# Two-layer trunk of gated linear attention, convolution, latent attention and cross-attention

A Trainium2 kernel in Tile, and a series of changes to it. Each change is traced through the code, then its result is given.

The kernel keeps the activations of 1024 tokens transposed, with features on partitions and two column halves of 512, and projects them with split high and low weights in three matmuls per tile. Each layer runs gated linear attention over blocks of 128 tokens, a short convolution, latent attention and a cross-attention over a memory. In the gated part, `gla_front` turns gates into running log decays measured from the middle of each block, and `gla_body` combines masked scores inside a block with a state `Q` carried from block to block. Python generators interleave the two head pairs with gates and convolutions so that the engines overlap. Tile orders the reads and writes of every tile, and tags with fixed slot counts limit how many tiles are live.

## The inputs

The reference program's inputs, by name, type and shape:

~~~text
x: float32 [1, 1024, 1024]
mem: float32 [1, 256, 1024]
positions: int32 [1, 1024]
norm_mix: float32 [2, 1024]
w_in: float32 [2, 1024, 3120]
gla_w_gate: float32 [2, 16, 192]
gla_b_gate: float32 [2, 192]
gla_norm: float32 [2, 96]
conv_w: float32 [2, 3, 256]
mla_q_norm: float32 [2, 256]
mla_w_uq: float32 [2, 256, 576]
mla_kv_norm: float32 [2, 256]
mla_w_ukv: float32 [2, 256, 768]
w_out: float32 [2, 1024, 1024]
norm_xattn: float32 [2, 1024]
norm_mem: float32 [2, 1024]
mem_wq: float32 [2, 1024, 512]
mem_wk: float32 [2, 1024, 512]
mem_wv: float32 [2, 1024, 512]
mem_wo: float32 [2, 512, 1024]
norm_final: float32 [1024]
~~~

## The kernel

This version passes the check below. Parts that the changes do not touch are left out, as marked.

~~~python
import math
from contextlib import ExitStack
import numpy as np
import concourse.bass as bass
import concourse.tile as tile
from concourse import mybir
from concourse._compat import with_exitstack
F32 = mybir.dt.float32
F32R = mybir.dt.float32r
I32 = mybir.dt.int32
U32 = mybir.dt.uint32
AF = mybir.ActivationFunctionType
ALU = mybir.AluOpType
AX = mybir.AxisListType
P = 128
D = 1024
S = 1024
NT = S // P
KT = D // P
DEPTH = 2
MEM = 256
EPS = 1e-6
DK = 48
DV = 96
CH = 64
TAU = 16.0
HEADS = 6
MHEADS = 4
SCALE = 1.0 / math.sqrt(96)
XSCALE = 1.0 / math.sqrt(128)
NWIN = 25
NEG = -1e30
def weave(*gens):
    live = [[g, n, 0.0] for g, n in gens]
    while live:
        for item in list(live):
            item[2] += item[1]
            while item[2] >= 1.0:
                item[2] -= 1.0
                try:
                    next(item[0])
                except StopIteration:
                    live.remove(item)
                    break
def chain(*gens):
    for g in gens:
        yield from g
def run(g):
    for _ in g:
        pass
BUFS = {"s": 64, "p": 9, "pt": 4, "tq": 1}
BANKS = {"mm": 1, "S": 4, "t": 2, "v": 1}
PAIR = {
    "q1": ("t", "mm"), "k1": ("v", "S"), "gv": ("S", "v"), "gg": ("S", "v"), "mg": ("mm", "t"),
    "conv0": ("mm", "S"), "conv1": ("S", "t"), "lat0": ("mm", "S"), "lat1": ("v", "t"),
    "op": ("S", "t"), "xo": ("t", "S"), "xq0": ("S", "t"), "xq": ("mm", "S"), "mk": ("mm", "t"),
    "mv": ("mm", "S"), "fin": ("v", "t"),
}
ON_VECTOR = {
    "win": (3,), "acc": (0, 2), "conv": (0, 2), "gla": (1, 3), "q": (0,), "mla": (0, 2),
    "wk": (0, 2), "wv": (0, 2), "wq": (0, 2),
}
class Trunk:
    def __init__(self, ctx, tc, A, depth=DEPTH, dbg=None):
        self.tc = tc
        self.nc = tc.nc
        self.A = A
        self.depth = depth
        self.dbg = dbg or {}
        self.cp = ctx.enter_context(tc.tile_pool(name="cp", bufs=1))
        self.sp = ctx.enter_context(tc.tile_pool(name="sp", bufs=1))
        self.wp = ctx.enter_context(tc.tile_pool(name="wp", bufs=1))
        self.mp = ctx.enter_context(tc.tile_pool(name="mp", bufs=1))
        self.dp = ctx.enter_context(tc.tile_pool(name="dp", bufs=1, space=bass.MemoryType.DRAM))
        self.pp = ctx.enter_context(tc.tile_pool(name="pp", bufs=1, space=bass.MemoryType.PSUM))
    def g(self, name, dtype=F32, tag="s", shape=None):
        return self.sp.tile(shape or [P, 512], dtype, tag=tag, bufs=BUFS[tag], name=name)
    def g2(self, name, dtype=F32, tag="s"):
        return [self.g(f"{name}_{c}", dtype, tag) for c in range(2)]
    def parts(self, name):
        return self.g2(name + "_h", F32R), self.g2(name + "_l", F32R)
    def psum(self, tag, name, shape=None):
        return self.pp.tile(shape or [P, 512], F32, tag=tag, bufs=BANKS[tag], name=name)
    def small(self, name, n=4):
        return self.mp.tile([P, n], F32, tag="small", bufs=16, name=name)
    def wraw(self, ap, shape, name):
        raw = self.wp.tile(shape, F32, tag="wr", bufs=2, name=name + "_r")
        self.nc.sync.dma_start(raw, ap)
        return raw
    def wsplit(self, raw, shape, name, eng=None, pin=False):
        hi = self.wp.tile(shape, F32R, tag="w", bufs=6, name=name + "_h")
        lo = self.wp.tile(shape, F32R, tag="w", bufs=6, name=name + "_l")
        ins = self.nc.scalar.copy(hi, raw)
        if pin:
            self.tc.keep_in_program_order(ins)
        n = shape[1]
        step = max(1, n // 2)
        for a in range(0, n, step):
            b = slice(a, a + step)
            self.sub(eng or self.nc.gpsimd, lo[:, b], raw[:, b], hi[:, b])
        return hi, lo
    def wload(self, ap, shape, name, eng=None):
        return self.wsplit(self.wraw(ap, shape, name), shape, name, eng)
    def wtile(self, ap, name, k=KT, eng=None):
        hi, lo = self.wload(ap.rearrange("p (k c) -> p k c", k=k), [P, k, ap.shape[1] // k], name, eng)
        return lambda kk: (hi[:, kk, :], lo[:, kk, :])
    def pick(self, what, n):
        return self.nc.vector if n % 4 in ON_VECTOR[what] else self.nc.gpsimd
    def sub(self, eng, lo, src, hi):
        eng.tensor_tensor(lo, src, hi.bitcast(F32), op=ALU.subtract)
    def mul(self, eng, out, a, b):
        eng.tensor_tensor(out, a, b, op=ALU.mult)
    def split(self, hi, lo, src, g=None, eng=None):
        nc = self.nc
        eng = eng or nc.vector
        if g is None:
            nc.scalar.copy(hi, src)
            self.sub(eng, lo, src, hi)
        else:
            nc.scalar.activation(hi, src, AF.Copy, scale=g)
            nc.vector.scalar_tensor_tensor(lo, src, g, hi.bitcast(F32), op0=ALU.mult, op1=ALU.subtract)
    def setup(self):
        nc, A, cp = self.nc, self.A, self.cp
        nc.scalar.preload_act_table_set("natural_log_exp_and_others")
        self.ident = cp.tile([P, P], F32, name="ident")
        nc.sync.dma_start(self.ident, A["c_ident"])
        one = self.g("one", tag="pt", shape=[P, P])
        nc.vector.memset(one, 1.0)
        self.ones = cp.tile([P, P], F32R, name="ones")
        nc.vector.tensor_copy(self.ones, one)
        self.eps = cp.tile([P, 1], F32, name="eps")
        nc.vector.memset(self.eps, EPS)
        self.gains = cp.tile([P, A["gains"].shape[1]], F32, name="gains")
        nc.sync.dma_start(self.gains, A["gains"])
    def setup2(self):
        nc, A, cp = self.nc, self.A, self.cp
        self.tri = cp.tile([P, P], F32, name="tri")
        nc.sync.dma_start(self.tri, A["c_tri"])
        self.gmask = cp.tile([P, P], F32, name="gmask")
        nc.sync.dma_start(self.gmask, A["c_gmask"])
        cm = self.g("cmaskr", tag="pt", shape=[P, 256])
        nc.sync.dma_start(cm, A["c_cmask"])
        self.cmask = cp.tile([P, 256], mybir.dt.bfloat16, name="cmask")
        nc.vector.tensor_copy(self.cmask, cm)
        dup = self.g("dupr", tag="pt", shape=[P, P])
        nc.sync.dma_start(dup, A["c_dup"])
        self.dup = cp.tile([P, P], F32R, name="dup")
        nc.vector.tensor_copy(self.dup, dup)
        self.atb = []
        for i in range(2):
            a = cp.tile([P, 2 * P], F32, name=f"atb{i}")
            nc.gpsimd.memset(a, 0.0)
            self.atb.append(a)
        self.atn = 0
    def gain(self, l, what, i=0):
        off = GOFF[(l, what)] + i
        return self.gains[:, off : off + 1]
    def rope_args(self):
        nc, A, cp = self.nc, self.A, self.cp
        self.te = cp.tile([P, S], F32, name="te")
        self.to = cp.tile([P, S], F32, name="to")
        posi = self.g("posi", I32, "p")
        for c in range(2):
            nc.sync.dma_start(
                posi[64 * c : 64 * c + 64], A["positions"][:, c * 512 : c * 512 + 512].broadcast_to([64, 512])
            )
        e = nc.vector
        ang = self.g("ang", tag="p")
        nc.vector.tensor_copy(ang, posi)
        o = GOFF["rope"]
        invf, ca, cb, cc = (self.gains[:, o + i : o + i + 1] for i in range(4))
        e.tensor_scalar(ang, ang, invf, 1.0, op0=ALU.mult, op1=ALU.mult)
        n = self.g("ropen", tag="p")
        magic = 1.5 * 2.0**23
        for inv, pieces in RED:
            e.tensor_scalar(n, ang, inv, magic, op0=ALU.mult, op1=ALU.add)
            e.tensor_scalar(n, n, -magic, 1.0, op0=ALU.add, op1=ALU.mult)
            for c in pieces:
                e.scalar_tensor_tensor(ang, n, -c, ang, op0=ALU.mult, op1=ALU.add)
        nc.scalar.activation(n, ang, AF.Abs)
        e.tensor_scalar(ang, ang, cb, cc, op0=ALU.mult, op1=ALU.add)
        e.scalar_tensor_tensor(ang, n, ca, ang, op0=ALU.mult, op1=ALU.add)
        pi = float(np.float32(math.pi))
        if pi > math.pi:
            pi = float(np.nextafter(np.float32(pi), np.float32(0)))
        e.tensor_scalar(ang, ang, pi, -pi, op0=ALU.min, op1=ALU.max)
        e.memset(self.te[0:64], 1.0)
        e.memset(self.to[64:128], 1.0)
        self.ang = ang
    def rope_tables(self):
        nc = self.nc
        for c in range(2):
            cs = slice(c * 512, c * 512 + 512)
            src = self.ang[64 * c : 64 * c + 64]
            nc.scalar.activation(self.te[64:128, cs], src, AF.Sin)
            nc.scalar.activation(self.to[0:64, cs], src, AF.Sin)
        ins = nc.scalar.preload_act_table_set("natural_log_exp_and_others")
        self.tc.keep_in_program_order(ins)
    def rstd_half(self, acc, out, n, name, scale=None, tag="mm"):
        nc = self.nc
        ps = self.psum(tag, f"{name}_ms")
        hi, lo = self.g(f"{name}_ah", F32R, "pt"), self.g(f"{name}_al", F32R, "pt")
        self.split(hi, lo, acc)
        nc.tensor.matmul(ps, self.ones, hi, start=True, stop=False)
        nc.tensor.matmul(ps, self.ones, lo, start=False, stop=True)
        nc.scalar.activation(out, ps, AF.Ln, scale=1.0 / n, bias=self.eps)
        nc.scalar.activation(out, out, AF.Exp, scale=-0.5)
        if scale is not None:
            nc.vector.tensor_scalar(out, out, scale, None, op0=ALU.mult)
    def begin_stream(self, l, what):
        self.xn = []
        self.acc = None
        self.norm_of = (l, what)
    def absorb(self, m, ht, c, name, src=None, acc_eng=None, tag="pt"):
        nc = self.nc
        l, what = self.norm_of
# ... lines 217 to 234 left out
    def mm3(self, ps, a, b, first, last, **k):
        nc = self.nc
        nc.tensor.matmul(ps, a[0], b[0], start=first, stop=False, **k)
        nc.tensor.matmul(ps, a[0], b[1], start=False, stop=False, **k)
        nc.tensor.matmul(ps, a[1], b[0], start=False, stop=last, **k)
    def proj(self, ps, w, xs, c):
        n = len(xs)
        for k in range(n):
            xh, xl = xs[k]
            self.mm3(ps, w(k), (xh[c], xl[c]), k == 0, k == n - 1)
    def prelude(self):
        nc, A = self.nc, self.A
        self.hd = [[self.dp.tile([P, 512], F32, name=f"hd{m}_{c}") for c in range(2)] for m in range(KT)]
        xt = [None] * NT
        def load(c, f):
            for t in range(4 * c, 4 * c + 4):
                if f == 0:
                    xt[t] = [None, None]
                xt[t][f] = self.g(f"x{t}_{f}")
                nc.sync.dma_start(xt[t][f], A["x"][t * P : (t + 1) * P, f * 512 : f * 512 + 512])
        shape = [P, KT, P]
        def first(i):
            return self.wraw(A["w_in"][0, i].rearrange("p (k c) -> p k c", k=KT), shape, f"win0_{i}")
        def split(i):
            hi, lo = self.wsplit(raws[i], shape, f"win0_{i}", pin=True)
            self.first.append(lambda k: (hi[:, k, :], lo[:, k, :]))
# ... lines 261 to 268 left out
        for c in range(2):
            for m in range(KT):
# ... lines 271 to 279 left out
                while len(late) > 3:
                    self.absorb(*late.pop(0), "h0", acc_eng=nc.gpsimd, tag="s")
                if c == 0 and m in (1, 5, 7):
                    split(len(self.first))
        while late:
            self.absorb(*late.pop(0), "h0", acc_eng=nc.gpsimd, tag="s")
    def mem_prelude(self):
        nc, A = self.nc, self.A
        self.memd = [self.dp.tile([P, 2, MEM], F32, name=f"memd{g}") for g in range(4)]
        ms = []
        for t in range(2):
            s = self.g2(f"mem{t}")
            r = self.small(f"memr{t}", 2)
            for f in range(2):
                nc.sync.dma_start(s[f], A["mem"][t * P : (t + 1) * P, f * 512 : f * 512 + 512])
                sq = self.g(f"memsq{t}_{f}", tag="pt")
                nc.scalar.activation(sq, s[f], AF.Square, accum_out=r[:, f : f + 1])
            nc.vector.tensor_tensor(r[:, 0:1], r[:, 0:1], r[:, 1:2], op=ALU.add)
            nc.scalar.activation(r[:, 0:1], r[:, 0:1], AF.Ln, scale=1.0 / D, bias=self.eps)
            nc.scalar.activation(r[:, 0:1], r[:, 0:1], AF.Exp, scale=-0.5)
            for f in range(2):
                nc.vector.tensor_scalar(s[f], s[f], r[:, 0:1], None, op0=ALU.mult)
            ms.append(s)
            yield
        for g in range(4):
            ps = self.psum("t", f"memt_{g}")
            for j in range(2):
                k = 2 * g + j
                for t in range(2):
                    nc.tensor.transpose(
                        ps[:, j * MEM + t * P : j * MEM + (t + 1) * P],
                        ms[t][k // 4][:, (k % 4) * P : (k % 4 + 1) * P], self.ident,
                    )
            mt = self.g(f"memT{g}", tag="pt")
            nc.vector.tensor_copy(mt, ps)
            nc.sync.dma_start(self.memd[g].rearrange("p k c -> p (k c)"), mt)
            yield
    def win(self, l, i, name, dst, tags=("mm", "S")):
        if l == 0 and i < 3:
            w = self.first[i]
        else:
            w = self.wtile(self.A["w_in"][l, i], f"win{l}_{i}", eng=self.pick("win", i))
        for c in range(2):
            ps = self.psum(tags[c], f"{name}_ps{c}")
            self.proj(ps, w, self.x1, c)
            self.nc.vector.tensor_tensor(dst(c), ps, self.R[c], op=ALU.mult)
            yield
    def silu(self, g, name):
        nc = self.nc
        tmp = self.g(name, tag="pt")
        nc.scalar.activation(tmp, g, AF.Exp, scale=-1.0)
        nc.vector.tensor_scalar(tmp, tmp, 1.0, 1.0, op0=ALU.add, op1=ALU.mult)
        for a in range(0, 512, 128):
            nc.vector.reciprocal(tmp[:, a : a + 128], tmp[:, a : a + 128])
        self.mul(nc.gpsimd, g, g, tmp)
    def gate(self, l, i, dram, name):
        gs = []
        def dst(c):
            gs.append(self.g(f"{name}_{c}", tag="pt"))
            return gs[-1]
        n = 0
        for _ in self.win(l, i, name, dst, PAIR[name[:2]]):
            self.silu(gs[n], f"{name}s_{n}")
            self.nc.sync.dma_start(dram[n], gs[n])
            n += 1
            yield
    def in_q(self, l, p, tags=("mm", "S")):
        self.gq[p] = self.g2(f"gq{l}_{p}")
        yield from self.win(l, 5 * p, f"gq{l}_{p}", lambda c: self.gq[p][c], tags)
    def in_k(self, l, p, tags=("mm", "S")):
        self.gk[p] = self.g2(f"gk{l}_{p}")
        yield from self.win(l, 5 * p + 1, f"gk{l}_{p}", lambda c: self.gk[p][c], tags)
    def in_v(self, l, f, tags=("mm", "S")):
        self.vf[f] = self.g2(f"vf{l}_{f}")
        yield from self.win(l, 2 + f, f"gv{l}_{f}", lambda c: self.vf[f][c], tags)
    def v_tokens(self, l):
        nc = self.nc
        for t in range(NT):
            ps = self.psum("t", f"gvt{l}_{t}")
            for f in range(3):
                nc.tensor.transpose(
                    ps[:, f * P : (f + 1) * P], self.vf[f][t // 4][:, (t % 4) * P : (t % 4 + 1) * P], self.ident
                )
            self.gv[t] = self.g(f"gv{l}_{t}", shape=[P, 384])
            nc.scalar.copy(self.gv[t], ps[:, :384])
            if t % 2 == 1:
                yield
    def gla_front(self, l, p):
        nc = self.nc
        bias = self.gain(l, "gbias", p)
        tot = self.mp.tile([P, 2 * NT], F32, tag="tot", bufs=2, name=f"tot{l}_{p}")
        dec = self.mp.tile([P, NT], F32, tag="dec", bufs=2, name=f"dec{l}_{p}")
        self.dec[p] = dec
        q0 = self.gq[p]
        q1 = self.g2(f"gq1_{l}_{p}")
        for c in range(2):
            a = self.g(f"gla_a{l}_{p}_{c}", tag="p")
            b = self.g(f"gla_b{l}_{p}_{c}", tag="p")
            ps = self.psum("t", f"z{l}_{p}_{c}")
            nc.tensor.matmul(ps, self.wg[:, p, :], self.glr[c][0:80], start=True, stop=True)
            nc.scalar.activation(a, ps, AF.Abs, bias=bias)
            nc.vector.tensor_scalar(b, ps, bias, 0.0, op0=ALU.add, op1=ALU.min)
            nc.scalar.activation(a, a, AF.Exp, scale=-1.0)
            nc.scalar.activation(a, a, AF.Ln, bias=1.0)
            nc.gpsimd.tensor_tensor(b, b, a, op=ALU.subtract)
            for j in (0, 256):
                js = slice(j, j + 256)
                nc.vector.tensor_tensor_scan(a[:, js], self.cmask, b[:, js], 0.0, op0=ALU.mult, op1=ALU.add)
            tc8 = tot[:, 8 * c : 8 * c + 8]
            nc.vector.tensor_copy(tc8, a.rearrange("p (n c) -> p n c", c=CH)[:, :, CH - 1])
            first = a.rearrange("p (t n c) -> p t n c", n=2, c=CH)[:, :, 0]
            nc.vector.tensor_tensor(
                first, first, tc8.rearrange("p (t n) -> p t n", n=2)[:, :, 0:1].broadcast_to([P, 4, CH]),
                op=ALU.subtract,
            )
            yield
            nc.scalar.activation(b, a, AF.Exp, scale=1.0 / TAU)
            nc.scalar.activation(a, a, AF.Exp, scale=-1.0 / TAU)
            for qd, hs in ((q1, slice(64, 128)), (q0, slice(0, 64))):
                nc.vector.scalar_tensor_tensor(
                    qd[c][hs], q0[c][hs], self.gain(l, "gqs", p)[hs], b[hs], op0=ALU.mult, op1=ALU.mult
                )
            nc.gpsimd.memset(q1[c][0:64], 0.0)
            nc.gpsimd.memset(q0[c][64:128], 0.0)
            self.mul(nc.gpsimd, self.gk[p][c], self.gk[p][c], a)
            yield
        n = NT - 1
        ends = tot[:, 1 : 2 * n + 1].rearrange("p (t n) -> p t n", n=2)[:, :, 0]
        starts = tot[:, 2 : 2 * n + 2].rearrange("p (t n) -> p t n", n=2)[:, :, 0]
        nc.vector.tensor_tensor(dec[:, 0:n], ends, starts, op=ALU.add)
        nc.scalar.activation(dec[:, 0:n], dec[:, 0:n], AF.Exp, scale=1.0 / TAU)
        self.gq[p] = (q0, q1)
    def gla_start(self, l):
        nc = self.nc
        self.dec = [None, None]
        raw = self.g(f"wgr{l}", tag="pt", shape=[80, 2, P])
        nc.sync.dma_start(raw, self.A["w_gate"][l])
        self.wg = self.g(f"wg{l}", F32R, shape=[80, 2, P])
        nc.scalar.copy(self.wg, raw)
        self.sub(nc.vector, self.wg[64:80], raw[64:80], self.wg[64:80])
        self.glr = self.g2(f"glr{l}", F32R)
        for c in range(2):
            z, q = self.glr[c], self.gq[0][c]
            nc.scalar.copy(z[0:80], q[0:80])
            self.sub(nc.vector, z[32:48], q[0:16], z[0:16])
            nc.scalar.copy(z[64:80], q[0:16])
        self.kr = self.g2(f"kr{l}")
        for c in range(2):
            for dst, (q, r) in enumerate(((0, 64), (1, 0), (1, 0), (0, 64))):
                nc.sync.dma_start(self.kr[c][dst * 16 : dst * 16 + 16], self.gq[q][c][r : r + 16])
    def gla_body(self, l, p):
        nc = self.nc
        q, k, dec = self.gq[p], self.gk[p], self.dec[p]
        Q = None
        st = None
        for t in range(NT):
            c = t // 4
            ts = slice((t % 4) * P, (t % 4 + 1) * P)
            if t % 4 == 0:
                ps = self.psum("t", f"kTps{l}_{p}_{t}")
                for j in range(4):
                    nc.tensor.transpose(ps[:, j * P : (j + 1) * P], k[c][:, j * P : (j + 1) * P], self.ident)
                kT = self.g(f"kT{l}_{p}_{t}", shape=[P, 4, P])
                nc.scalar.copy(kT, ps.rearrange("p (j c) -> p j c", j=4))
            gv = self.gv[t]
            pair = slice(2 * p * DV, 2 * (p + 1) * DV)
            at = self.psum("S", f"at{l}_{p}_{t}")
            for h in range(2):
                nc.tensor.matmul(at[:, h * P : (h + 1) * P], k[c][:, ts], q[h][c][:, ts], start=True, stop=True)
            ab = self.atb[self.atn % 2]
            self.atn += 1
            nc.vector.copy_predicated(
                ab.rearrange("p (h c) -> p h c", h=2),
                self.gmask.bitcast(U32).rearrange("p (o c) -> p o c", o=1).broadcast_to([P, 2, P]),
                at[:, : 2 * P].rearrange("p (h c) -> p h c", h=2),
            )
            if t % 2 == 0:
                osb = self.g(f"osb{l}_{p}_{t}", tag="p", shape=[P, 2, 192])
            o = self.psum("v", f"o{l}_{p}_{t}")
            for h in range(2):
                oc = slice(h * DV, (h + 1) * DV)
                nc.tensor.matmul(
                    o[:, oc], ab[:, h * P : (h + 1) * P], gv[:, (2 * p + h) * DV : (2 * p + h + 1) * DV],
                    start=True, stop=st is None, skip_group_check=True,
                )
                if st is not None:
                    nc.tensor.matmul(
                        o[:, oc], q[h][c][:, ts], st[:, oc], start=False, stop=True, skip_group_check=True,
                    )
            if t < NT - 1:
                u = self.psum("S", f"up{l}_{p}_{t}")
                nc.tensor.matmul(u[:, 0:192], kT[:, t % 4, :], gv[:, pair], start=True, stop=True)
                if Q is None:
                    Q = self.mp.tile([P, 192], F32, tag="Q", bufs=2, name=f"Q{l}_{p}")
                    nc.vector.tensor_copy(Q, u[:, 0:192])
                else:
                    nc.vector.scalar_tensor_tensor(
                        Q, Q, dec[:, t - 1 : t], u[:, 0:192], op0=ALU.mult, op1=ALU.add
                    )
                st = self.mp.tile([P, 192], F32, tag="st", bufs=3, name=f"st{l}_{p}_{t}")
                nc.scalar.activation(st, Q, AF.Copy, scale=dec[:, t : t + 1])
            nc.scalar.copy(osb[:, t % 2, :], o[:, 0:192])
            if t % 2 == 1:
                sq = self.g(f"osq{l}_{p}_{t}", tag="p", shape=[P, 2, 192])
                self.mul(nc.gpsimd, sq, osb, osb)
                ms = self.small(f"oms{l}_{p}_{t}", 4)
                nc.vector.tensor_reduce(ms, sq.rearrange("p t (h d) -> p (t h) d", d=DV), axis=AX.X, op=ALU.add)
                nc.scalar.activation(ms, ms, AF.Ln, scale=1.0 / DV, bias=self.eps)
                nc.scalar.activation(ms, ms, AF.Exp, scale=-0.5)
                for j in range(2):
                    tt = t - 1 + j
                    ov = self.gv[tt][:, 192 * p : 192 * p + 192]
                    nc.vector.tensor_tensor(
                        ov.rearrange("p (h d) -> p h d", d=DV), osb[:, j].rearrange("p (h d) -> p h d", d=DV),
                        ms[:, 2 * j : 2 * j + 2].rearrange("p (a o) -> p a o", o=1).broadcast_to([P, 2, DV]),
                        op=ALU.mult,
                    )
                    nc.sync.dma_start(self.god[tt][:, 192 * p : 192 * p + 192], ov)
                yield
    def gla_mix(self, l):
# ... lines 500 to 506 left out
        for c in range(2):
# ... lines 508 to 511 left out
            for f in range(3):
# ... lines 513 to 516 left out
                nc.sync.dma_start(gt, self.ggd[f][c])
                ps = self.psum("t", f"gmps{l}_{f}_{c}")
                for j in range(4):
                    nc.tensor.transpose(ps[:, j * P : (j + 1) * P], go[j][:, f * P : (f + 1) * P], self.ident)
                nc.vector.scalar_tensor_tensor(gt, ps, self.gain(l, "gnorm", f), gt, op0=ALU.mult, op1=ALU.mult)
                self.split(hi[c], lo[c], gt, eng=self.pick("gla", f + c))
                yield
    def conv(self, l, j):
        nc = self.nc
        base = 10 + 4 * j
        tags = PAIR[f"conv{j}"]
        u = self.g2(f"cc{l}_{j}")
        y = self.g2(f"cy{l}_{j}")
        self.cy[j] = y
        yield from self.win(l, base, f"cc{l}_{j}", lambda c: u[c], tags)
        tmp = {}
        def dst(name):
            def f(c):
                tmp[c] = self.g(f"{name}{l}_{j}_{c}", tag="pt")
                return tmp[c]
            return f
        w = [self.gain(l, "conv", 2 * k + j) for k in range(3)]
        c = 0
        for _ in self.win(l, base + 1, f"ch{l}_{j}", dst("ch"), tags):
            self.mul(nc.gpsimd, u[c], u[c], tmp[c])
            nc.scalar.activation(y[c], u[c], AF.Copy, scale=w[2])
            for s in (1, 2):
                nc.vector.scalar_tensor_tensor(
                    y[c][:, s:], u[c][:, : 512 - s], w[2 - s], y[c][:, s:], op0=ALU.mult, op1=ALU.add
                )
                if c == 1:
                    nc.vector.scalar_tensor_tensor(
                        y[1][:, :s], u[0][:, 512 - s :], w[2 - s], y[1][:, :s], op0=ALU.mult, op1=ALU.add
                    )
            c += 1
            yield
        c = 0
        for _ in self.win(l, base + 3, f"cg{l}_{j}", dst("cg"), tags):
            self.silu(tmp[c], f"cgs{l}_{j}_{c}")
            self.mul(nc.gpsimd, y[c], y[c], tmp[c])
            c += 1
            yield
        c = 0
        for _ in self.win(l, base + 2, f"cb{l}_{j}", dst("cb"), tags):
            self.mul(nc.gpsimd, y[c], y[c], tmp[c])
            c += 1
            yield
# ... lines 564 to 605 left out
    def mla_w(self, l, i):
        hi, lo = self.wload(
            self.A["w_lat"][l, i].rearrange("p (k c) -> p k c", k=2), [P, 2, 384], f"wlat{l}_{i}"
        )
        return lambda k, a, b: (hi[:, k, a:b], lo[:, k, a:b])
# ... lines 611 to 695 left out
    def mla_tail(self, l, h, ip):
# ... lines 697 to 735 left out
        if hh == 0:
            self.tq = self.mp.tile([P, 256], F32, tag="avt", bufs=2, name=f"avt{l}_{p}_{ip}")
# ... lines 738 to 748 left out
    def mla_pair_begin(self, l, p):
        nc = self.nc
        self.mgp = self.g2(f"mgl{l}_{p}")
        for c in range(2):
            nc.sync.dma_start(self.mgp[c], self.mgd[p][c])
        self.mix[5 + p] = self.parts(f"mix{l}_{5 + p}")
    def mla_qk(self, l, p):
        yield from self.mla_k(l, p)
        for h in (2 * p, 2 * p + 1):
            yield from self.mla_q(l, h)
# ... lines 759 to 790 left out
    def res_in(self, m, name):
        hr = self.g2(f"{name}{m}", tag="p")
        for c in range(2):
            self.nc.sync.dma_start(hr[c], self.hd[m][c])
        return hr
    def out_tile(self, m, w, xs, name, tags):
        nc = self.nc
        hr = self.res_in(m, name + "r")
        for c in range(2):
            ps = self.psum(tags[c], f"{name}_ps{m}_{c}")
            self.proj(ps, w, xs, c)
            nc.vector.tensor_tensor(hr[c], ps, hr[c], op=ALU.add)
            self.absorb(m, hr[c], c, name)
            yield
    def out_proj(self, l):
        self.begin_stream(l, "xattn")
        for m in range(KT):
            w = self.wtile(self.A["w_out"][l, m], f"wout{l}_{m}")
            yield from self.out_tile(m, w, self.mix, f"op{l}", PAIR["op"])
# ... lines 810 to 846 left out
    def x_q(self, l, h):
        nc = self.nc
        w = self.wtile(self.A["w_mem"][l, 8 + h], f"wq{l}_{h}", eng=self.pick("wq", h))
        qs = self.parts(f"xq{l}_{h}")
        self.xq[h] = qs
        for c in range(2):
            ps = self.psum(PAIR["xq" if h else "xq0"][c], f"xqps{l}_{h}_{c}")
            self.proj(ps, w, self.x2, c)
            tq = self.g(f"xtq{l}_{h}_{c}", tag="tq")
            nc.vector.tensor_tensor(tq, ps, self.R[c], op=ALU.mult)
            self.split(qs[0][c], qs[1][c], tq)
            yield
# ... lines 859 to 919 left out
    def x_out(self, l):
        self.begin_stream(l + 1, "mix")
        for m in range(KT):
            if m % 2 == 0:
                hi, lo = self.wload(
                    self.A["w_mem"][l, 12 + m // 2].rearrange("p (k c) -> p k c", k=8), [P, 8, P], f"wo{l}_{m}"
                )
            w = lambda k: (hi[:, (m % 2) * 4 + k, :], lo[:, (m % 2) * 4 + k, :])
            yield from self.out_tile(m, w, self.ot, f"xo{l}", PAIR["xo"])
    def x_final(self, l, out):
# ... lines 930 to 953 left out
        for t in range(NT):
# ... lines 955 to 964 left out
            for ks in (range(3), range(3, 4)) if t == 0 else (range(4),):
                for nh, ps in enumerate(pss):
                    for k in ks:
                        a = tuple(x[c][:, ts] for x in self.ot[k])
                        self.mm3(ps, a, w[nh * 4 + k], False, k == 3, skip_group_check=True)
                if t == 0 and ks[0] == 0:
                    yield
            for nh, ps in enumerate(pss):
                sq = self.g(f"fsq{t}_{nh}", tag="pt")
                nc.scalar.activation(sq, ps, AF.Square, accum_out=r[:, nh : nh + 1])
            nc.vector.tensor_tensor(r[:, 0:1], r[:, 0:1], r[:, 1:2], op=ALU.add)
            nc.scalar.activation(r[:, 0:1], r[:, 0:1], AF.Ln, scale=1.0 / D, bias=self.eps)
            nc.scalar.activation(r[:, 0:1], r[:, 0:1], AF.Exp, scale=-0.5)
            for nh, ps in enumerate(pss):
                y = self.g(f"fh{t}_{nh}", tag="p")
                nc.vector.scalar_tensor_tensor(y, ps, r[:, 0:1], nf[nh], op0=ALU.mult, op1=ALU.mult)
                nc.sync.dma_start(out[t * P : (t + 1) * P, nh * 512 : nh * 512 + 512], y)
            yield
    def dump(self, key):
        if key in self.dbg:
            for m in range(KT):
                for c in range(2):
                    self.nc.sync.dma_start(
                        self.dbg[key][m * P : (m + 1) * P, c * 512 : c * 512 + 512], self.hd[m][c]
                    )
    def dram(self, name, n, shape):
        return [self.dp.tile(shape, F32, name=f"{name}{i}") for i in range(n)]
    def go(self, out):
        tc = self.tc
        self.mgd = [self.dram(f"mgd{i}_", 2, [P, 512]) for i in range(3)]
        self.ggd = [self.dram(f"ggd{i}_", 2, [P, 512]) for i in range(3)]
        self.god = self.dram("god", NT, [P, 384])
        self.yd = [self.dram(f"yd{i}_", 2, [P, 512]) for i in range(2)]
        self.setup()
        self.prelude()
        self.setup2()
        self.layers(out)
    def layers(self, out):
        for l in range(self.depth):
# ... lines 1004 to 1006 left out
            self.gq, self.gk = [None, None], [None, None]
            self.R = self.acc
            for c in range(2):
                self.rstd_half(self.acc[c], self.R[c], D, f"n1_{l}_{c}", tag="t")
            self.vf = [None] * 3
            self.gv = [None] * NT
            head = [self.in_q(l, 0, ("S", "S")), self.in_k(l, 0, ("S", "S")), self.in_v(l, 0, ("mm", "v"))]
            weave(*((g, 1) for g in head))
            run(self.in_q(l, 1, PAIR["q1"]))
            if l == 0:
                run(self.mem_prelude())
            run(self.in_k(l, 1, PAIR["k1"]))
            if l == 0:
                self.rope_args()
            self.gla_start(l)
            values = chain(*(self.in_v(l, f, PAIR["gv"]) for f in (1, 2)))
            weave((values, 0.5), (chain(self.gla_front(l, 0), self.gla_front(l, 1)), 1))
            run(self.v_tokens(l))
            fill = chain(
                *(self.gate(l, 22 + i, self.mgd[i], f"mg{l}_{i}") for i in range(3)),
                *(self.gate(l, 7 + i, self.ggd[i], f"gg{l}_{i}") for i in range(3)),
                self.conv(l, 0),
            )
            bodies = [self.gla_body(l, 0), self.gla_body(l, 1)]
            for _ in range(4):
                for b in bodies:
                    next(b, None)
                    for _ in range(2):
                        next(fill, None)
            for b in bodies:
                run(b)
            run(fill)
            if l == 0:
                self.rope_tables()
            self.kp = [None] * HEADS
            self.qp = [None] * HEADS
            conv = self.conv(l, 1)
            run(self.latent(l, "ckv", 20))
            run(self.latent(l, "cq", 18))
            self.wkn = self.mla_w(l, 2)
            for _ in range(2):
                next(conv)
            run(self.krope(l))
            run(self.mla_k(l, 0))
            run(conv)
            run(self.mla(l))
            run(self.out_proj(l))
            self.dump(f"mix{l}")
            self.x2 = self.xn
            self.R = self.acc
            for c in range(2):
                self.rstd_half(self.acc[c], self.R[c], D, f"n2_{l}_{c}", scale=XSCALE, tag="t")
            self.xq = [None] * MHEADS
            self.ot = [None] * MHEADS
            mem_kv = self.mem_kv(l)
            next(mem_kv)
            run(self.x_q(l, 0))
            run(mem_kv)
            last = l == self.depth - 1 == DEPTH - 1
            out_gen = self.x_final(l, out) if last else self.x_out(l)
            run(self.x_heads(l, out_gen if last else iter(())))
            run(out_gen)
            if not last:
                self.dump(f"xat{l}")
@with_exitstack
def tile_trunk(ctx: ExitStack, tc: tile.TileContext, A, out, depth=DEPTH, dbg=None):
    Trunk(ctx, tc, A, depth, dbg).go(out)
def _gain_layout():
    off, n = {}, 0
    for l in range(DEPTH):
        for what, k in (
            ("mix", 8), ("xattn", 8), ("mem", 8), ("cq", 2), ("ckv", 2),
            ("conv", 6), ("gbias", 2), ("gqs", 2), ("gnorm", 3),
        ):
            off[(l, what)] = n
            n += k
    off["rope"] = n
    n += 4
    return off, n
GOFF, NGAIN = _gain_layout()
def _reduction():
    def pieces(c, bits, count):
        out = []
        for i in range(count - 1):
            e = math.floor(math.log2(c)) - bits + 1
            p = math.floor(c / 2.0**e) * 2.0**e
            out.append(p)
            c -= p
        out.append(float(np.float32(c)))
        return out
# ... lines 1097 to 1103 left out
RED = _reduction()
# ... lines 1105 to 1132 left out
def _take(w, cols):
    cols = np.asarray(cols)
    out = np.zeros((w.shape[0], len(cols)), w.dtype)
    out[:, cols >= 0] = w[:, cols[cols >= 0]]
    return out
def _ktile(w):
    k, n = w.shape
    return w.reshape(k // P, P, n).transpose(1, 0, 2).reshape(P, -1)
def layout(i):
# ... lines 1142 to 1166 left out
    for l in range(DEPTH):
# ... lines 1168 to 1171 left out
        if l < DEPTH - 1:
            for m in range(0, KT, 2):
                b.append(np.concatenate([_ktile(w[:, (m + j) * P : (m + j + 1) * P]) for j in range(2)], axis=1))
        else:
            for nh in range(2):
                for g in range(2):
# ... lines 1178 to 1180 left out
    wg = f("gla_w_gate")
    gp = np.zeros((DEPTH, 80, 2, P), wg.dtype)
    gb = np.zeros((DEPTH, 2, P), wg.dtype)
    for h in range(4):
        r = 64 * (h % 2) + 16
# ... lines 1186 to 1188 left out
    a["w_gate"] = gp
    g = np.zeros((P, NGAIN), np.float32)
    qs = np.zeros((P, 2), np.float32)
    for r in (16, 80):
        qs[r : r + DK] = np.float32(DK**-0.5)
    for l in range(DEPTH):
        def put(what, cols):
            o = GOFF[(l, what)]
            g[:, o : o + cols.shape[1]] = cols
        put("mix", f("norm_mix")[l].reshape(8, P).T)
# ... lines 1199 to 1202 left out
        put("conv", f("conv_w")[l].reshape(6, P).T)
        put("gbias", gb[l].T)
        put("gqs", qs)
        put("gnorm", np.concatenate([f("gla_norm")[l]] * 4).reshape(3, P).T)
    inv = (1.0 / (np.float32(10000.0) ** (np.arange(0, 32, 2, dtype=np.float32) / np.float32(32)))).astype(np.float32)
    ro = GOFF["rope"]
    for base in (0, 64):
        for r in range(64):
            p = base + r
            g[p, ro] = inv[r % 16]
            if r < 32:
                g[p, ro + 1 : ro + 4] = (-1.0, 0.0, np.float32(math.pi / 2))
            else:
                g[p, ro + 1 : ro + 4] = (0.0, -1.0 if r < 48 else 1.0, 0.0)
    a["gains"] = g
    a["x"] = f("x")[0]
    a["mem"] = f("mem")[0]
    a["positions"] = f("positions")
    a["norm_final"] = f("norm_final").reshape(1, D)
    a["c_ident"] = np.eye(P, dtype=np.float32)
    t = np.arange(P)
    a["c_tri"] = np.where(t[None, :] <= t[:, None], 0.0, NEG).astype(np.float32)
    a["c_gmask"] = (t[:, None] <= t[None, :]).astype(np.float32)
    cm = np.ones((P, 256), np.float32)
    cm[:, ::CH] = 0.0
    a["c_cmask"] = cm
    dup = np.zeros((P, P), np.float32)
    for r in range(64):
        dup[r, r % 32 :: 32] = 1.0
        dup[64 + r, r % 32 :: 32] = 1.0
    a["c_dup"] = dup
    return {n: np.ascontiguousarray(v) for n, v in a.items()}
def kernel(**inputs):
    import concourse.bacc as bacc
    from concourse.bass_utils import run_bass_kernel_spmd
    nc = bacc.Bacc("TRN2", target_bir_lowering=False, num_devices=1)
    arrays, A = {}, {}
    for name, v in layout(inputs).items():
        arrays[f"in_{name}"] = v
        A[name] = nc.dram_tensor(f"in_{name}", v.shape, mybir.dt.from_np(v.dtype), kind="ExternalInput").ap()
    out = nc.dram_tensor("out_0", (S, D), F32, kind="ExternalOutput").ap()
    with tile.TileContext(nc, schedule_with_timeline_sim=True) as tc:
        tile_trunk(tc, A, out)
    r = run_bass_kernel_spmd(nc, [arrays], core_ids=[0])
    return r.results[0]["out_0"].reshape(1, S, D)
~~~

## The check

Each version is built for the chip and then run in the instruction-level simulator with its race detector on. The run must end, and the outputs must be finite and agree with the reference within bounds. A version can fail by a data race (a PSUM bank conflict among them), a semaphore race, a deadlock, NaN or inf, wrong values, a read of memory that it has not written, or a refusal by the build. The simulator fills memory that was never written with NaN and refuses most reads of bytes that still belong to an earlier tile. Tile gives a tile its slot at its first write; tiles of one tag take their slots in the order in which the code first writes them, while other ready work may be reordered; a deadlock over slots is found when the kernel is built.

## Change 1, to the kernel above

~~~diff
--- before.py
+++ after.py
@@ -469,13 +469,14 @@
             if t < NT - 1:
                 u = self.psum("S", f"up{l}_{p}_{t}")
                 nc.tensor.matmul(u[:, 0:192], kT[:, t % 4, :], gv[:, pair], start=True, stop=True)
+                Qn = self.mp.tile([P, 192], F32, tag="Q", bufs=2, name=f"Q{l}_{p}_{t}")
                 if Q is None:
-                    Q = self.mp.tile([P, 192], F32, tag="Q", bufs=2, name=f"Q{l}_{p}")
-                    nc.vector.tensor_copy(Q, u[:, 0:192])
+                    nc.vector.tensor_copy(Qn, u[:, 0:192])
                 else:
                     nc.vector.scalar_tensor_tensor(
-                        Q, Q, dec[:, t - 1 : t], u[:, 0:192], op0=ALU.mult, op1=ALU.add
+                        Qn, Q, dec[:, t - 1 : t], u[:, 0:192], op0=ALU.mult, op1=ALU.add
                     )
+                Q = Qn
                 st = self.mp.tile([P, 192], F32, tag="st", bufs=3, name=f"st{l}_{p}_{t}")
                 nc.scalar.activation(st, Q, AF.Copy, scale=dec[:, t : t + 1])
             nc.scalar.copy(osb[:, t % 2, :], o[:, 0:192])
~~~

The change gives each step of gla_body a fresh tile Qn under tag "Q" for the running state, where one Q per head pair was updated in place. Two things are to be checked: whether the two slots of tag "Q" suffice for the states both interleaved gla_body generators hold at once, and whether st and the next update read the Q of the right step.

`layers` advances the two bodies in turn, and `gla_body` yields only where `t % 2 == 1`. The first writes of tag "Q" therefore run: body 0 steps 0 and 1, body 1 steps 0 and 1, body 0 step 2. The tag has `bufs=2`. Body 0 fills both slots; its step 0 state comes free once `st` and the step 1 update have read it, and body 1's step 0 takes that slot.

Body 1's step 1 writes a new `Qn` while it reads its own `Q`, so it asks for a third slot. One slot holds body 1's step 0 state, released only after this very update. The other holds body 0's step 1 state, last read by body 0's step 2 update, which needs a new slot too and stands behind body 1's step 1 in the order of first writes. Neither comes free.

The values would be right: `Q = Qn` stands before the `st` activation, and the next update reads that `Q`. The circle over tag "Q" still stops the build.

Verdict: it deadlocks.

Result: the version deadlocked.

~~~text
DeadlockException: Deadlock detected!
Tile Q0_1_1_1271 (needed by I-1272, InstTensorScalarPtr from kernel.py::476) is waiting for a slot of tag 'Q' of pool 'mp' (bufs=2); all of that tag's slots are held by Q0_0_1_1144, Q0_1_0_1255.
Tile o0_1_2_1492 (needed by I-1493, InstMatmult from kernel.py::461) is waiting for a slot of tag 'v' of pool 'pp' (bufs=1); all of that tag's slots are held by o0_0_3_1386.
Tile at0_1_3_1504 (needed by I-1505, InstMatmult from kernel.py::448) is waiting for a slot of tag 'S' of pool 'pp' (bufs=4); all of that tag's slots are held by up0_0_2_1375, up0_0_3_1391, up0_1_1_1269, up0_1_2_1497.
[cut]
~~~

## Change 2, to the kernel above

~~~diff
--- before.py
+++ after.py
@@ -132,6 +132,7 @@
         nc.vector.memset(self.eps, EPS)
         self.gains = cp.tile([P, A["gains"].shape[1]], F32, name="gains")
         nc.sync.dma_start(self.gains, A["gains"])
+        self.ngbias = cp.tile([P, 2 * DEPTH], F32, name="ngbias")
     def setup2(self):
         nc, A, cp = self.nc, self.A, self.cp
         self.tri = cp.tile([P, P], F32, name="tri")
@@ -146,6 +147,9 @@
         nc.sync.dma_start(dup, A["c_dup"])
         self.dup = cp.tile([P, P], F32R, name="dup")
         nc.vector.tensor_copy(self.dup, dup)
+        for l in range(self.depth):
+            o = GOFF[(l, "gbias")]
+            nc.vector.tensor_scalar(self.ngbias[:, 2 * l : 2 * l + 2], self.gains[:, o : o + 2], -1.0, None, op0=ALU.mult)
         self.atb = []
         for i in range(2):
             a = cp.tile([P, 2 * P], F32, name=f"atb{i}")
@@ -327,10 +331,11 @@
     def silu(self, g, name):
         nc = self.nc
         tmp = self.g(name, tag="pt")
-        nc.scalar.activation(tmp, g, AF.Exp, scale=-1.0)
-        nc.vector.tensor_scalar(tmp, tmp, 1.0, 1.0, op0=ALU.add, op1=ALU.mult)
-        for a in range(0, 512, 128):
-            nc.vector.reciprocal(tmp[:, a : a + 128], tmp[:, a : a + 128])
+        nc.scalar.activation(tmp, g, AF.Abs)
+        nc.scalar.activation(tmp, tmp, AF.Exp, scale=-1.0)
+        nc.scalar.activation(tmp, tmp, AF.Ln, bias=1.0)
+        nc.vector.scalar_tensor_tensor(tmp, g, 0.0, tmp, op0=ALU.min, op1=ALU.subtract)
+        nc.scalar.activation(tmp, tmp, AF.Exp)
         self.mul(nc.gpsimd, g, g, tmp)
     def gate(self, l, i, dram, name):
         gs = []
@@ -378,10 +383,10 @@
             ps = self.psum("t", f"z{l}_{p}_{c}")
             nc.tensor.matmul(ps, self.wg[:, p, :], self.glr[c][0:80], start=True, stop=True)
             nc.scalar.activation(a, ps, AF.Abs, bias=bias)
-            nc.vector.tensor_scalar(b, ps, bias, 0.0, op0=ALU.add, op1=ALU.min)
+            nc.scalar.activation(b, ps, AF.Relu, bias=self.ngbias[:, 2 * l + p : 2 * l + p + 1], scale=-1.0)
             nc.scalar.activation(a, a, AF.Exp, scale=-1.0)
             nc.scalar.activation(a, a, AF.Ln, bias=1.0)
-            nc.gpsimd.tensor_tensor(b, b, a, op=ALU.subtract)
+            nc.gpsimd.tensor_tensor(b, b, a, op=ALU.add)
             for j in (0, 256):
                 js = slice(j, j + 256)
                 nc.vector.tensor_tensor_scan(a[:, js], self.cmask, b[:, js], 0.0, op0=ALU.mult, op1=ALU.add)
@@ -393,12 +398,10 @@
                 op=ALU.subtract,
             )
             yield
-            nc.scalar.activation(b, a, AF.Exp, scale=1.0 / TAU)
-            nc.scalar.activation(a, a, AF.Exp, scale=-1.0 / TAU)
-            for qd, hs in ((q1, slice(64, 128)), (q0, slice(0, 64))):
-                nc.vector.scalar_tensor_tensor(
-                    qd[c][hs], q0[c][hs], self.gain(l, "gqs", p)[hs], b[hs], op0=ALU.mult, op1=ALU.mult
-                )
+            nc.scalar.activation(b, a, AF.Exp, scale=-1.0 / TAU)
+            nc.scalar.activation(a, a, AF.Exp, scale=1.0 / TAU)
+            nc.vector.scalar_tensor_tensor(q0[c], q0[c], self.gain(l, "gqs", p), b, op0=ALU.mult, op1=ALU.mult)
+            nc.scalar.copy(q1[c][64:128], q0[c][64:128])
             nc.gpsimd.memset(q1[c][0:64], 0.0)
             nc.gpsimd.memset(q0[c][64:128], 0.0)
             self.mul(nc.gpsimd, self.gk[p][c], self.gk[p][c], a)
@@ -407,7 +410,7 @@
         ends = tot[:, 1 : 2 * n + 1].rearrange("p (t n) -> p t n", n=2)[:, :, 0]
         starts = tot[:, 2 : 2 * n + 2].rearrange("p (t n) -> p t n", n=2)[:, :, 0]
         nc.vector.tensor_tensor(dec[:, 0:n], ends, starts, op=ALU.add)
-        nc.scalar.activation(dec[:, 0:n], dec[:, 0:n], AF.Exp, scale=1.0 / TAU)
+        nc.scalar.activation(dec[:, 0:n], dec[:, 0:n], AF.Exp, scale=-1.0 / TAU)
         self.gq[p] = (q0, q1)
     def gla_start(self, l):
         nc = self.nc
@@ -1019,11 +1022,15 @@
             if l == 0:
                 self.rope_args()
             self.gla_start(l)
-            values = chain(*(self.in_v(l, f, PAIR["gv"]) for f in (1, 2)))
-            weave((values, 0.5), (chain(self.gla_front(l, 0), self.gla_front(l, 1)), 1))
-            run(self.v_tokens(l))
+            gates = [self.gate(l, 22 + i, self.mgd[i], f"mg{l}_{i}") for i in range(3)]
+            values = chain(*(self.in_v(l, f, PAIR["gv"]) for f in (1, 2)), gates[0])
+            weave((values, 0.75), (chain(self.gla_front(l, 0), self.gla_front(l, 1)), 1))
+            vt = self.v_tokens(l)
+            next(vt)
+            next(gates[1])
+            run(vt)
             fill = chain(
-                *(self.gate(l, 22 + i, self.mgd[i], f"mg{l}_{i}") for i in range(3)),
+                *gates[1:],
                 *(self.gate(l, 7 + i, self.ggd[i], f"gg{l}_{i}") for i in range(3)),
                 self.conv(l, 0),
             )
~~~

The change rewrites silu with Abs, Exp and Ln, builds the gate in gla_front from Relu with a negated bias, scales q0 whole, and starts two gates earlier. Two things are to be checked: whether the signs of b, a and dec agree through every exponential, and whether the earlier gates can always obtain their "pt", "w" and PSUM slots in the order of first writes.

The Trainium skill's page "ScalarE: Activation LUTs" gives an activation as func(scale * in + bias). With z = `ps` + `bias`, the `AF.Relu` line yields max(-z, 0), and adding ln(1 + exp(-|z|)) makes `b` equal to -log sigmoid(z). The scan, `tot` and the offset on `first` are linear, so `a` and `tot` are negated sums. The query factor and `dec` take `-1.0 / TAU`, the key factor `1.0 / TAU`; all agree. The copy of `q0[c][64:128]` into `q1` stands behind the whole multiply and ahead of the memset that clears that half. In `silu`, min(g, 0) - ln(1 + exp(-|g|)) is log sigmoid, and the last Exp makes it the sigmoid.

Each gate half takes two of four "pt" slots, last read by that half's gpsimd multiply and its DMA; `gla_front` and `v_tokens` take none. `next(gates[1])` keeps two of six "w" slots until the first `next(fill)`, which runs its second half before another weight is split. Banks "mm" and "t" are emptied by readers printed right behind their matmuls or transposes. Every slot waits only on earlier code, so no circle forms.

Verdict: it passes the check.

Result: the version passed the check.

## Change 3, on top of change 2

~~~diff
--- before.py
+++ after.py
@@ -398,10 +398,12 @@
                 op=ALU.subtract,
             )
             yield
-            nc.scalar.activation(b, a, AF.Exp, scale=-1.0 / TAU)
-            nc.scalar.activation(a, a, AF.Exp, scale=1.0 / TAU)
-            nc.vector.scalar_tensor_tensor(q0[c], q0[c], self.gain(l, "gqs", p), b, op0=ALU.mult, op1=ALU.mult)
-            nc.scalar.copy(q1[c][64:128], q0[c][64:128])
+            nc.scalar.activation(b, a, AF.Exp, scale=1.0 / TAU)
+            nc.scalar.activation(a, a, AF.Exp, scale=-1.0 / TAU)
+            for qd, hs in ((q1, slice(64, 128)), (q0, slice(0, 64))):
+                nc.vector.scalar_tensor_tensor(
+                    qd[c][hs], q0[c][hs], self.gain(l, "gqs", p)[hs], b[hs], op0=ALU.mult, op1=ALU.mult
+                )
             nc.gpsimd.memset(q1[c][0:64], 0.0)
             nc.gpsimd.memset(q0[c][64:128], 0.0)
             self.mul(nc.gpsimd, self.gk[p][c], self.gk[p][c], a)
~~~

The change gives the two Exp activations in gla_front the opposite scale signs and writes q1 and q0 by two half-partition multiplies instead of one multiply and a copy. Two things are to be checked: whether the scales applied to a match the sign of its running sum and of dec, and whether q1 takes the upper half of q0 before the memset clears it.

In the version it starts from, `b` is max(-z, 0) plus ln(1 + exp(-|z|)), which is -log sigmoid(z) and never negative. The scan sums it into `a`, and the offset on `first` makes `a` one rising sum over each block of 128 that reaches 0 at the end of the first chunk. For a key j before a query i, a_i - a_j is thus the sum of `b` over positions j + 1 to i, at least 0.

The diff multiplies queries by exp(a / TAU) and keys by exp(-a / TAU), so the pair's weight is exp((a_i - a_j) / TAU), which grows with distance. For z = 0 and 127 positions it is exp(127 · 0.693 / 16), about 245, where the decay is 1/245. `dec` still takes `-1.0 / TAU` and decays, so the state disagrees with the scores as well.

The halves are sound: `q1` comes first in the loop and reads `q0[c][64:128]` before the memset clears it. The inverted decay gives wrong outputs.

Verdict: it gives wrong values.

Result: the version gave wrong values.

~~~text
output 0 (1, 1024, 1024): relative error 1.239e+00 (under 2e-2 is asked for); farthest at (0, 116, 530): 12.590102195739746 for -7.196854591369629
~~~

## Change 4, to the kernel above

~~~diff
--- before.py
+++ after.py
@@ -1222,7 +1222,8 @@
     a["c_ident"] = np.eye(P, dtype=np.float32)
     t = np.arange(P)
     a["c_tri"] = np.where(t[None, :] <= t[:, None], 0.0, NEG).astype(np.float32)
-    a["c_gmask"] = (t[:, None] <= t[None, :]).astype(np.float32)
+    same = (t[:, None] // CH == t[None, :] // CH) & (t[:, None] <= t[None, :])
+    a["c_gmask"] = same.astype(np.float32)
     cm = np.ones((P, 256), np.float32)
     cm[:, ::CH] = 0.0
     a["c_cmask"] = cm
~~~

The change restricts c_gmask to pairs of positions in the same chunk of CH, where it admitted every earlier position in the block of 128. Two things are to be checked: whether each query in a block's second chunk still receives the keys of its first chunk, and whether the offset subtracted from first in gla_front suits the pairs the mask admits.

`at` holds scores with keys on partitions and queries on columns, and `copy_predicated` moves only pairs that `gmask` admits into `ab`, which was set to 0.0 in `setup2`. The new mask asks for equal `t // CH` with CH = 64. For queries 64 to 127 it rejects keys 0 to 63: 64 · 64 = 4096 pairs out of the 8256 causal ones in a block, and their entries in `ab` stay 0.

Nothing else in `gla_body` brings those keys in. The second matmul adds `st`, which at step t was made at step t - 1 from earlier blocks; at step 0 there is none. The block's own keys enter `u` and `Q`, and so serve only later blocks. Each second-chunk query loses the 64 keys of its block's first chunk.

The offset on `first` refers both chunks to the boundary between them. For two positions of one chunk it cancels in the product of query and key factors, so the admitted pairs keep the right weight. The missing sums make the outputs wrong.

Verdict: it gives wrong values.

Result: the version gave wrong values.

~~~text
output 0 (1, 1024, 1024): relative error 7.296e-01 (under 2e-2 is asked for); farthest at (0, 972, 853): -11.067703247070312 for 5.712553977966309
~~~

## Change 5, to the kernel above

~~~diff
--- before.py
+++ after.py
@@ -48,7 +48,7 @@
 def run(g):
     for _ in g:
         pass
-BUFS = {"s": 64, "p": 9, "pt": 4, "tq": 1}
+BUFS = {"s": 63, "p": 9, "pt": 4, "tq": 1}
 BANKS = {"mm": 1, "S": 4, "t": 2, "v": 1}
 PAIR = {
     "q1": ("t", "mm"), "k1": ("v", "S"), "gv": ("S", "v"), "gg": ("S", "v"), "mg": ("mm", "t"),
@@ -455,29 +455,31 @@
             )
             if t % 2 == 0:
                 osb = self.g(f"osb{l}_{p}_{t}", tag="p", shape=[P, 2, 192])
+            before = st
+            if t < NT - 1:
+                u = self.psum("S", f"up{l}_{p}_{t}")
+                nc.tensor.matmul(u[:, 0:192], kT[:, t % 4, :], gv[:, pair], start=True, stop=True)
+                Qn = self.mp.tile([P, 192], F32, tag="Q", bufs=2, name=f"Q{l}_{p}_{t}")
+                if Q is None:
+                    nc.vector.tensor_copy(Qn, u[:, 0:192])
+                else:
+                    nc.vector.scalar_tensor_tensor(
+                        Qn, Q, dec[:, t - 1 : t], u[:, 0:192], op0=ALU.mult, op1=ALU.add
+                    )
+                Q = Qn
+                st = self.mp.tile([P, 192], F32, tag="st", bufs=4, name=f"st{l}_{p}_{t}")
+                nc.scalar.activation(st, Q, AF.Copy, scale=dec[:, t : t + 1])
             o = self.psum("v", f"o{l}_{p}_{t}")
             for h in range(2):
                 oc = slice(h * DV, (h + 1) * DV)
                 nc.tensor.matmul(
                     o[:, oc], ab[:, h * P : (h + 1) * P], gv[:, (2 * p + h) * DV : (2 * p + h + 1) * DV],
-                    start=True, stop=st is None, skip_group_check=True,
+                    start=True, stop=before is None, skip_group_check=True,
                 )
-                if st is not None:
+                if before is not None:
                     nc.tensor.matmul(
-                        o[:, oc], q[h][c][:, ts], st[:, oc], start=False, stop=True, skip_group_check=True,
+                        o[:, oc], q[h][c][:, ts], before[:, oc], start=False, stop=True, skip_group_check=True,
                     )
-            if t < NT - 1:
-                u = self.psum("S", f"up{l}_{p}_{t}")
-                nc.tensor.matmul(u[:, 0:192], kT[:, t % 4, :], gv[:, pair], start=True, stop=True)
-                if Q is None:
-                    Q = self.mp.tile([P, 192], F32, tag="Q", bufs=2, name=f"Q{l}_{p}")
-                    nc.vector.tensor_copy(Q, u[:, 0:192])
-                else:
-                    nc.vector.scalar_tensor_tensor(
-                        Q, Q, dec[:, t - 1 : t], u[:, 0:192], op0=ALU.mult, op1=ALU.add
-                    )
-                st = self.mp.tile([P, 192], F32, tag="st", bufs=3, name=f"st{l}_{p}_{t}")
-                nc.scalar.activation(st, Q, AF.Copy, scale=dec[:, t : t + 1])
             nc.scalar.copy(osb[:, t % 2, :], o[:, 0:192])
             if t % 2 == 1:
                 sq = self.g(f"osq{l}_{p}_{t}", tag="p", shape=[P, 2, 192])
~~~

The change moves the state update in gla_body ahead of the output matmuls, which read before, makes Qn fresh each step, gives "st" four slots and cuts "s" to 63. Two things are to be checked: whether two "Q" slots suffice for the states both interleaved bodies hold, and whether before is the preceding step's st, still in its slot when read.

Tag "Q" has `bufs=2`, and each step below `NT - 1` now first-writes its own `Qn`. A body yields after steps 1, 3, 5 and 7, and `layers` turns to body 0 first, so the order of first writes is body 0 steps 0 and 1, body 1 steps 0 and 1, body 0 step 2. When body 1 has written its step 0, the slots hold body 0's step 1 state and body 1's step 0 state.

Body 1's step 1 update then needs a slot for `Qn`. Its own step 0 state is an operand of that update and is released only after it. Body 0's step 1 state is released after body 0's step 2 update, which must itself obtain a slot and comes later in the tag's order. Each wait leads back to the other, so the build deadlocks.

`before = st` is taken ahead of the update, so it names the preceding step's state. A paused body keeps one `st` and a running one keeps two, three of the four slots; that place is sound.

Verdict: it deadlocks.

Result: the version deadlocked.

~~~text
DeadlockException: Deadlock detected!
Tile Q0_1_1_1266 (needed by I-1267, InstTensorScalarPtr from kernel.py::466) is waiting for a slot of tag 'Q' of pool 'mp' (bufs=2); all of that tag's slots are held by Q0_0_1_1139, Q0_1_0_1252.
Tile o0_1_2_1498 (needed by I-1499, InstMatmult from kernel.py::475) is waiting for a slot of tag 'v' of pool 'pp' (bufs=1); all of that tag's slots are held by o0_0_3_1392.
Tile at0_1_3_1504 (needed by I-1505, InstMatmult from kernel.py::448) is waiting for a slot of tag 'S' of pool 'pp' (bufs=4); all of that tag's slots are held by up0_0_2_1370, up0_0_3_1386, up0_1_1_1264, up0_1_2_1492.
[cut]
~~~

## Change 6, to the kernel above

~~~diff
--- before.py
+++ after.py
@@ -393,12 +393,10 @@
                 op=ALU.subtract,
             )
             yield
-            nc.scalar.activation(b, a, AF.Exp, scale=1.0 / TAU)
-            nc.scalar.activation(a, a, AF.Exp, scale=-1.0 / TAU)
-            for qd, hs in ((q1, slice(64, 128)), (q0, slice(0, 64))):
-                nc.vector.scalar_tensor_tensor(
-                    qd[c][hs], q0[c][hs], self.gain(l, "gqs", p)[hs], b[hs], op0=ALU.mult, op1=ALU.mult
-                )
+            nc.scalar.activation(b, a, AF.Exp, scale=-1.0 / TAU)
+            nc.scalar.activation(a, a, AF.Exp, scale=1.0 / TAU)
+            nc.vector.scalar_tensor_tensor(q0[c], q0[c], self.gain(l, "gqs", p), b, op0=ALU.mult, op1=ALU.mult)
+            nc.scalar.copy(q1[c][64:128], q0[c][64:128])
             nc.gpsimd.memset(q1[c][0:64], 0.0)
             nc.gpsimd.memset(q0[c][64:128], 0.0)
             self.mul(nc.gpsimd, self.gk[p][c], self.gk[p][c], a)
~~~

The change swaps the scale signs of the two Exp activations in gla_front, scales q0 in one multiply and copies its upper half into q1. Two things are to be checked: whether q1[c][64:128] takes the scaled values before the memset clears that half of q0, and whether the new signs agree with the sign of the running sum in a and with dec.

The multiply scales all 128 partitions of `q0[c]` in place, and `nc.scalar.copy(q1[c][64:128], q0[c][64:128])` stands behind it and ahead of the two memsets. Tile tracks the copy's read after the multiply's write, and the memset's write after the copy's read. So `q1` takes the scaled upper half before `q0[c][64:128]` is cleared, and this place holds.

Here `b` is min(z, 0) - ln(1 + exp(-|z|)), the log sigmoid, which is never positive. The scan and the offset on `first` make `a` a falling sum over each block. For a key j before a query i, a_i - a_j is at most 0, and the decay is exp((a_i - a_j) / TAU). The diff gives queries exp(-a / TAU) and keys exp(a / TAU), whose product is the inverse: for z = 0 and 127 positions about 245 instead of 1/245.

`dec` still applies `1.0 / TAU` to the same negative totals and decays, so the state contradicts the scores too. The attention weights grow with distance, and the outputs are wrong.

Verdict: it gives wrong values.

Result: the version gave wrong values.

~~~text
output 0 (1, 1024, 1024): relative error 1.239e+00 (under 2e-2 is asked for); farthest at (0, 116, 530): 12.59010124206543 for -7.196854591369629
~~~
